# A change to a kernel

A Trainium2 kernel in Tile. Each change is traced through the code before it is run; then its result is given, and at the end why.

## The inputs

From the reference program:

~~~python
D_MODEL = 1024
BATCH = 1
SEQ = 1024
DEPTH = 1
DEC_BATCH = 1
DEC_SEQ = 64
PAST_LEN = 1024
CHUNK = 64
N_PREV_CHUNKS = 8
BAND_PAST = N_PREV_CHUNKS * CHUNK
BAND = BAND_PAST + CHUNK
HEAD_DIM = 64
H_A = 8
H_B = 8
WIDTH_A = H_A * HEAD_DIM
WIDTH_B = H_B * HEAD_DIM
MIX_WIDTH = WIDTH_A + WIDTH_B
IN_COLS = 3 * WIDTH_A + 3 * WIDTH_B + H_B
REL_CLIP = 128
Q_BLOCK = 128
N_MEM = 256
H_M = 4
HEAD_DIM_M = D_MODEL // H_M
D_FF = 2816
CONV_W = 3
EPS = 1e-6
kernel_name = "hybrid_chunk_band_fox_stream_step"
_drawn_inputs = setup_inputs
def setup_inputs(seed: int = 0) -> dict:
    key = jax.random.key(seed)
    ks = jax.random.split(key, 32)
    f32 = jnp.float32
    L = DEPTH
    la = min(BAND_PAST, PAST_LEN)
    def nrm(k, shape, scale=1.0):
        return jax.random.normal(k, shape, f32) * scale
    def gain(k, shape):
        return 1.0 + 0.1 * nrm(k, shape)
    return {
        'x_prompt': nrm(ks[0], (BATCH, SEQ, D_MODEL)),
        'x_sample': nrm(ks[1], (DEC_BATCH, DEC_SEQ, D_MODEL)),
        'cache_a_k': nrm(ks[2], (L, DEC_BATCH, la, H_A, HEAD_DIM)),
        'cache_a_v': nrm(ks[3], (L, DEC_BATCH, la, H_A, HEAD_DIM)),
        'cache_b_k': nrm(ks[4], (L, DEC_BATCH, PAST_LEN, H_B, HEAD_DIM)),
        'cache_b_v': nrm(ks[5], (L, DEC_BATCH, PAST_LEN, H_B, HEAD_DIM)),
        'cache_b_logf': jax.nn.log_sigmoid(3.0 + nrm(ks[6], (L, DEC_BATCH, PAST_LEN, H_B))),
        'cache_mem_k': nrm(ks[7], (L, DEC_BATCH, N_MEM, H_M, HEAD_DIM_M)),
        'cache_mem_v': nrm(ks[8], (L, DEC_BATCH, N_MEM, H_M, HEAD_DIM_M)),
        'state_conv': nrm(ks[9], (L, DEC_BATCH, CONV_W - 1, D_FF)),
        'mem_prompt': nrm(ks[10], (BATCH, N_MEM, D_MODEL)),
        'w_in': nrm(ks[11], (L, D_MODEL, IN_COLS), D_MODEL ** -0.5),
        'b_f': 3.0 + 0.1 * nrm(ks[12], (L, H_B)),
        'g_qa': gain(ks[13], (L, HEAD_DIM)),
        'g_ka': gain(ks[14], (L, HEAD_DIM)),
        'rel_bias': nrm(ks[15], (L, H_A, 2 * REL_CLIP + 1), 0.1),
        'g_qb': gain(ks[16], (L, HEAD_DIM)),
        'g_kb': gain(ks[17], (L, HEAD_DIM)),
        'w_o': nrm(ks[18], (L, MIX_WIDTH, D_MODEL), MIX_WIDTH ** -0.5),
        'g_norm1': gain(ks[19], (L, D_MODEL)),
        'g_norm2': gain(ks[20], (L, D_MODEL)),
        'g_mem': gain(ks[21], (L, D_MODEL)),
        'w_mq': nrm(ks[22], (L, D_MODEL, D_MODEL), D_MODEL ** -0.5),
        'w_mkv': nrm(ks[23], (L, D_MODEL, 2 * D_MODEL), D_MODEL ** -0.5),
        'g_mq': gain(ks[24], (L, HEAD_DIM_M)),
        'g_mk': gain(ks[25], (L, HEAD_DIM_M)),
        'w_mo': nrm(ks[26], (L, D_MODEL, D_MODEL), D_MODEL ** -0.5),
        'g_norm3': gain(ks[27], (L, D_MODEL)),
        'w_up': nrm(ks[28], (L, D_MODEL, 2 * D_FF), D_MODEL ** -0.5),
        'w_conv': nrm(ks[29], (L, CONV_W, D_FF), CONV_W ** -0.5),
        'b_conv': nrm(ks[30], (L, D_FF), 0.02),
        'w_down': nrm(ks[31], (L, D_FF, D_MODEL), D_FF ** -0.5),
    }
def setup_inputs(seed=0):
    import zlib
    import numpy as np
    out = dict(_drawn_inputs(seed))
    spreads = {}
    factors = {'cache_b_logf': 2.864,
     'g_qa': 7.228,
     'rel_bias': 8.0,
     'g_norm2': 4.99,
     'g_mq': 4.36,
     'b_conv': 5.477}
    for name, (base, spread) in spreads.items():
        noise = np.random.default_rng([zlib.crc32(name.encode()), seed]).standard_normal(out[name].shape)
        drawn = base * np.exp(spread * noise) if base else spread * noise
        out[name] = __import__('jax').numpy.asarray(drawn.astype(out[name].dtype))
    for name, factor in factors.items():
        out[name] = (out[name] * factor).astype(out[name].dtype)
    return out
~~~

## The kernel

This version passes the check below. Parts that the changes do not touch are left out, as marked.

~~~python
from contextlib import ExitStack
import concourse.bass as bass
import concourse.tile as tile
from concourse import mybir
from concourse._compat import with_exitstack
F32 = mybir.dt.float32
F32R = mybir.dt.float32r
ACT = mybir.ActivationFunctionType
ALU = mybir.AluOpType
AX = mybir.AxisListType
PSUM = bass.MemoryType.PSUM
DRAM = bass.MemoryType.DRAM
P = 128
T = 1024
S = 64
N = T + S
D = 1024
KT = 8
# ... lines 19 to 27 left out
EPS = 1e-6
NEG = -1e30
BIG = 3e38
SPLIT = ((0, 0), (0, 1), (1, 0))
CHUNKS = ((0, 384), (384, 384), (768, 320))
H, Q = N // 2, N // 4
ROWS = (0, 4, 1, 5, 2, 6, 3, 7)
NG = NF // 2
@with_exitstack
def hybrid_step(ctx: ExitStack, tc: tile.TileContext, i: dict, o: dict):
    nc = tc.nc
    act, dve, pool, pe = nc.scalar, nc.vector, nc.gpsimd, nc.tensor
    def f32(ap):
        return ap.bitcast(F32)
    act.preload_act_table_set("natural_log_exp_and_others")
    const = ctx.enter_context(tc.tile_pool(name="const", bufs=1, side="left"))
    dram = ctx.enter_context(tc.tile_pool(name="dram", bufs=1, space=DRAM))
    ident = const.tile([P, P], F32, name="ident")
    pool.memset(ident, 0.0)
    pool.affine_select(out=ident, in_=ident, compare_op=ALU.not_equal, fill=1.0, base=0,
# ... lines 48 to 57 left out
    rows = dram.tile([8, S, 769], F32, name="rows")
    negc = dram.tile([8, T], F32, name="negc")
    negs = dram.tile([8, N], F32, name="negs")
    def rsq(pl, ms, out, n, rows=P):
        y = pl.tile([rows, n], F32, name="rsq_y", bufs=3)
        a = pl.tile([rows, n], F32, name="rsq_a", bufs=3)
        act.activation(y, ms, ACT.Ln)
        act.activation(y, y, ACT.Exp, scale=-0.5)
        dve.tensor_tensor(a, ms, y, op=ALU.mult)
# ... lines 67 to 83 left out
    wk = right.enter_context(tc.tile_pool(name="wk", bufs=1, side="right"))
    heads = ExitStack()
    wa = heads.enter_context(tc.tile_pool(name="wa", bufs=1, side="right"))
    def bank(tag):
        return ps.tile([P, 512], F32, name=tag, bufs=1 if tag in ("tq", "O") else 2)
# ... lines 89 to 91 left out
    wp = weights.enter_context(tc.tile_pool(name="wp", bufs=1, side="left"))
# ... lines 93 to 105 left out
    def split_w(p, k, raw):
        nw = 392 if p == 0 else 384
        hi = wp.tile([P, 392], F32R, name="whi", bufs=12)
        lo = wp.tile([P, 392], F32R, name="wlo", bufs=12)
        act.copy(hi[:, :nw], raw[:, :nw])
        e = dve if p == 0 else pool
        e.tensor_tensor(lo[:, :nw], raw[:, :nw], f32(hi[:, :nw]), op=ALU.subtract)
        return hi, lo
    def split_x(hi, lo, raw, k, e=None):
# ... lines 115 to 118 left out
        dve.scalar_tensor_tensor(lo, raw, gcol[:, 0, k:k + 1], f32(hi), op0=ALU.mult, op1=ALU.subtract)
    def mem_stats():
# ... lines 121 to 124 left out
        dve.tensor_scalar(msum, msum, EPS, None, op0=ALU.add)
        rsq(wk, msum, rmem, 2)
        dve.tensor_scalar(emem, msum, EPS, None, op0=ALU.mult)
    xns = {}
    def load_stats(t, place=None):
        rows = P if t < NT else S
# ... lines 131 to 139 left out
        rows = P if t < NT else S
# ... lines 141 to 144 left out
    def stats_end(t0, t1):
        ms = wk.tile([P, 9], F32, name="ms1", bufs=2)
        n = t1 - t0
        dve.tensor_scalar(ms[:, :n], ssq[:, t0:t1], EPS, None, op0=ALU.add)
        rsq(wk, ms[:, :n], rstd1[:, t0:t1], n)
        dve.tensor_scalar(eps1[:, t0:t1], ms[:, :n], EPS, None, op0=ALU.mult)
# ... lines 151 to 158 left out
    def split_col(c, k, raw, e=None):
        if k % 4 == 0:
            for a, part in enumerate(("hi", "lo")):
# ... lines 162 to 165 left out
    def sample_columns(raw):
        def gain():
            pool.tensor_tensor(raw, raw, gcol[:, 0].rearrange("p (k o) -> p k o", o=1).broadcast_to([P, KT, S]), op=ALU.mult)
        def split():
            xs = sample_place(F32R, "xs")
            sample_x.append(xs)
            act.copy(xs[:, :, 0], raw)
            dve.tensor_tensor(xs[:, :, 1], raw, f32(xs[:, :, 0]), op=ALU.subtract)
# ... lines 174 to 177 left out
    warm = bank("tq")
    for _ in range(WARM):
        pe.transpose(warm[:, :P], ident, ident)
# ... lines 181 to 202 left out
    quad = [bank(tag) for tag in ("tq", "O", "PT", "PT")]
# ... lines 204 to 211 left out
    def stats4(part, st=[]):
        if not part:
            st.append(bank("pj")[:, :8].rearrange("p (t z) -> p t z", z=2))
            for t in range(4):
                pe.matmul(st[0][:, t], quads[0][:, 0, t * P:t * P + P], two, start=True, stop=True)
            return
        ms = wk.tile([P, 9], F32, name="ms1", bufs=2)
        dve.tensor_scalar(ms[:, :4], st[0][:, :, 0], EPS, None, op0=ALU.add)
        rsq(wk, ms[:, :4], rstd1[:, 0:4], 4)
        dve.tensor_scalar(eps1[:, 0:4], ms[:, :4], EPS, None, op0=ALU.mult)
    sq4, raw4, m8, r8 = [], [], {}, {}
    def quad_ev(t):
# ... lines 224 to 227 left out
        act.copy(raw4[0][:, t], quad[t][:, 0:256])
    def quad_mean(n):
        m = m8[n] = wa.tile([P, 2, 4], F32, name="m8", bufs=2)
        c = slice(2 * n, 2 * n + 2)
        dve.tensor_reduce(m.rearrange("p t h -> p (t h)"), sq4[0][:, c].rearrange("p t (h d) -> p (t h) d", h=4), axis=AX.X, op=ALU.add)
# ... lines 233 to 288 left out
    def squares(src, rows):
        sq = wk.tile([P, 256], F32, name="sq", bufs=2)
        act.activation(sq[:rows], src, ACT.Square, scale=0.125)
        return sq
    def qk_norm(p, sq, raw, eps_ap, rows, stored=True, qk=None):
# ... lines 294 to 296 left out
        dve.tensor_reduce(m[:rows], sq[:rows].rearrange("p (h d) -> p h d", h=4), axis=AX.X, op=ALU.add)
# ... lines 298 to 313 left out
    def gained(*items, at_once=False):
        for n, (hi, lo, src, g, rows) in enumerate(items):
# ... lines 316 to 318 left out
            dve.scalar_tensor_tensor(lo, src[rows], g[rows], f32(hi[rows]), op0=ALU.mult, op1=ALU.subtract)
# ... lines 320 to 322 left out
    def weave(main, subs):
        j = 0
        for x, f in enumerate(main):
# ... lines 326 to 331 left out
    def place(main, subs):
        for n, f in enumerate(main):
# ... lines 334 to 337 left out
    def products(p, t):
        nw = 392 if p == 0 else 384
        pj = bank("pj")
        def one(n):
            k, (a, b) = n // 3, SPLIT[n % 3]
# ... lines 343 to 346 left out
    class Block:
# ... lines 348 to 353 left out
        def early_v(self):
# ... lines 355 to 358 left out
            dve.scalar_tensor_tensor(g.v[:, j, :, 1], src, rstd1[:, t:t + 1], f32(g.v[:, j, :, 0]), op0=ALU.mult, op1=ALU.subtract)
# ... lines 360 to 362 left out
        def evict(self, pj):
            self.raw = wa.tile([P, 392], F32, name="qkraw", bufs=2)
            act.copy(self.raw, pj[:, :392])
        def parts(self):
            t = self.t
            self.sq = squares(self.raw[:, 0:256], P)
# ... lines 369 to 371 left out
        def norm(self):
# ... lines 373 to 375 left out
            self.qk, self.k = qk_norm(0, self.sq, self.raw, eps1[:, t:t + 1], P, qk=g.qk[:, j])
            dve.tensor_copy(g.v[:, j, :, 0], self.vf)
            dve.tensor_tensor(g.v[:, j, :, 1], self.vf, f32(g.v[:, j, :, 0]), op=ALU.subtract)
        def turn(self):
# ... lines 380 to 387 left out
            tq = bank(self.tag).rearrange("p (a b) -> p a b", a=4)
            if g.q is None:
                g.q = wa.tile([P, 2, 256], F32R, name="q", bufs=2)
            for h in range(4):
                pe.transpose(tq[:, h], self.qk[:, h].rearrange("p a d -> p (a d)"), ident)
# ... lines 393 to 395 left out
    def group_turn(p, g):
        kind = p // 4
        tq = bank("tq")
        for n in range(4):
            pe.transpose(tq[:, n * P:n * P + P], g.qk[:, n % 2, n // 2 * 2:n // 2 * 2 + 2].rearrange("p h d -> p (h d)"), ident)
# ... lines 401 to 404 left out
        for h in range(2):
            dve.scalar_tensor_tensor(g.k[HALF[h], h, 1], keys[HALF[h]], gd[HALF[h], kind, 1:2], f32(g.k[HALF[h], h, 0]), op0=ALU.mult, op1=ALU.subtract)
# ... lines 407 to 409 left out
        for h in range(2):
            dve.scalar_tensor_tensor(g.q[HALF[1 - h], h], queries[HALF[h]], gd[HALF[h], kind, 0:1], f32(g.q[HALF[h], h]), op0=ALU.mult, op1=ALU.subtract)
    def proj(p, t, pj):
# ... lines 413 to 416 left out
        act.copy(raw, pj[:, 0:256])
        sq = squares(pj[:, 0:256], P)
# ... lines 419 to 421 left out
        def norm():
            nonlocal qk, kflat
            g.qk = g.qk or wa.tile([P, 2, 4, 64], F32, name="qk", bufs=2)
            qk, kflat = qk_norm(p, sq, raw, eps1[:, t:t + 1], P, p >= 4 or t >= 4, g.qk[:, j])
            dve.tensor_copy(g.v[:, j, :, 0], vf)
            dve.tensor_tensor(g.v[:, j, :, 1], vf, f32(g.v[:, j, :, 0]), op=ALU.subtract)
# ... lines 428 to 439 left out
    def proj_sample(p, subs):
        nw = 392 if p == 0 else 384
        pj = bank("pj")
# ... lines 443 to 446 left out
        act.copy(sm[:, :nw], pj[S:, :nw])
        dve.tensor_tensor(sm[:, :nw], pj[:S, :nw], sm[:, :nw], op=ALU.add)
        sq = squares(sm[:, 0:256], S)
# ... lines 450 to 454 left out
        def norm():
            nonlocal qk, ko
            qk, ko = qk_norm(p, sq, sm, eps1[:S, 8:9], S)
# ... lines 458 to 466 left out
    def forget():
# ... lines 468 to 474 left out
        def logs():
# ... lines 476 to 478 left out
            dve.scalar_tensor_tensor(c, u, -1.0, z, op0=ALU.add, op1=ALU.subtract)
# ... lines 480 to 482 left out
            dve.tensor_tensor(z, z, c, op=ALU.subtract)
            dve.scalar_tensor_tensor(lf.rearrange("p t h -> p (t h)"), fl, 0.0, z, op0=ALU.min, op1=ALU.subtract)
            nc.sync.dma_start(o["logf"][0:T].rearrange("(t p) h -> p t h", p=P), lf[:, 0:NT])
            nc.sync.dma_start(o["logf"][T:N], lf[:S, NT])
        def turned(c0):
# ... lines 488 to 490 left out
            tp = bank("tq").rearrange("p (a b) -> p a b", a=4)
            n = min(4, 9 - c0)
            for t in range(c0, c0 + n):
                pe.transpose(tp[:8, t - c0], lf[:, t], ident)
# ... lines 495 to 510 left out
        def back(n):
            tp = bank("tq").rearrange("p (a b) -> p a b", a=4)
            tf = tp.rearrange("p a b -> p (a b)")
            if n == T:
                for t in range(NT):
                    pe.transpose(tf[:, t * 8:t * 8 + 8], cs[:8, t * P:(t + 1) * P], ident[:8, :8])
                dve.tensor_copy(ctok.rearrange("p t h -> p (t h)"), tf[:, 0:64])
            else:
                pe.transpose(tf[:S, 0:8], cs[:8, T:N], ident[:8, :8])
                ev = tf[:S, 0:8].rearrange("p (q two) -> p q two", two=2)
                dve.tensor_copy(stok[0:S], ev[:, :, 0])
                act.copy(stok[S:P], ev[:, :, 1])
# ... lines 523 to 541 left out
    def key_parts(p, w0, t, bank_only):
# ... lines 543 to 545 left out
        for first in range(1 if bank_only else 9 - n):
            cost, parts, x = 0, [], 0
            while x < n:
# ... lines 549 to 551 left out
                parts.append(((first + x) * P, where[x], m * P))
                cost += max(2, m)
                x += m
            if best is None or cost < best[0]:
                best = cost, first * P, parts
        return best[1:]
    class Attn:
        def __init__(self, p, g, h):
            self.p, self.g, self.h = p, g, h
            self.lo = max(0, 2 * g - 4) if p < 4 else 0
# ... lines 562 to 567 left out
        def score(self, j, sp=None):
# ... lines 569 to 583 left out
                sp = ps.tile([P, 2, 512], F32, name="S", bufs=1).rearrange("p a b -> p (a b)")
            q = groups[p, g].q[:, h, j * P:(j + 1) * P]
            off, parts = key_parts(p, w0, t, bank_only)
            for a, k0, m in parts:
# ... lines 588 to 596 left out
        def values(self):
            (a0, a1), (b0, b1) = self.window(0), self.window(1)
            blocks = list(range(a0, b1 + 1))
            self.full = [b for b in blocks if b0 <= b <= a1]
            self.last = blocks[-1]
            self.pts = {}
            r = []
            chunks = [blocks[c:c + 4] for c in range(0, len(blocks), 4)]
            for n, ch in enumerate(chunks):
                r += [lambda ch=ch: self.turn(ch, 0), lambda ch=ch: self.turn(ch, 1)]
                if n:
                    r.append(lambda ch=chunks[n - 1]: self.sum(ch))
            return r + [lambda ch=chunks[-1]: self.sum(ch)]
        def turn(self, ch, j):
            if ch[0] not in self.pts:
                hi = wk.tile([P, 4, 2, P], F32R, name="pth", bufs=2)
                lo = wk.tile([P, 4, 2, P], F32R, name="ptl", bufs=2)
                for b in ch:
                    self.pts[b] = (hi, lo, b - ch[0])
            hi, lo, _ = self.pts[ch[0]]
# ... lines 617 to 621 left out
            pt = bank("PT").rearrange("p (a b) -> p a b", a=4)
            for b in bl:
                pe.transpose(pt[:, b - ch[0]], self.s[j][:, (b - w0) * P:(b - w0 + 1) * P], ident)
            act.copy(hi[:, f:f + n, j], pt[:, f:f + n])
            dve.tensor_tensor(lo[:, f:f + n, j], pt[:, f:f + n], f32(hi[:, f:f + n, j]), op=ALU.subtract)
        def sum(self, ch):
            p, g, h = self.p, self.g, self.h
            (a0, a1), (b0, b1) = self.window(0), self.window(1)
            first = ch[0] <= self.full[0] <= ch[-1]
            if first:
                self.op = bank("O")[:, :256].rearrange("p (a b) -> p a b", a=2)
            op = self.op
            steps = [(b, m) for b in sorted(ch, key=lambda b: (b in self.full, b)) for m in range(2)]
            if first:
                steps.sort(key=lambda x: x != (self.full[0], 0))
            for b, m in steps:
                cols = slice(0 if b <= a1 else 1, 2 if b >= b0 else 1)
                v = groups[p, b // 2].v[:, b % 2, h].rearrange("p a d -> p (a d)")
                x = self.pts[b][2]
                r = 64 if m and b not in self.full else P
                pe.matmul(op[:r, cols], v[:, :r], self.pts[b][m][:, x, cols], start=first and (b, m) == steps[0], stop=ch[-1] == self.last and (b, m) == steps[-1])
            if ch[-1] != self.last:
                return
            if h == 0:
                mixes[p, g] = wa.tile([P, 256], F32, name="mix", bufs=2)
            mix = mixes[p, g]
            tmp = wa.tile([64, 256], F32, name="otmp", bufs=2)
            of = op.rearrange("p a b -> p (a b)")
            act.copy(tmp, of[64:])
            dve.tensor_tensor(mix[h * 64:(h + 1) * 64], of[:64], tmp, op=ALU.add)
            if h == 1:
                nc.sync.dma_start(mixd[p, :, g * 256:(g + 1) * 256], mix)
# ... lines 654 to 661 left out
        first = held[:]
# ... lines 663 to 672 left out
    QUARTERS = ("hi", "lo")
# ... lines 674 to 684 left out
    def split_wm(n, y):
# ... lines 686 to 688 left out
        hi, lo = (t[:, c] for t in wm[n, z])
        raw = raw_of[n, z][:, c]
        act.copy(hi, raw)
        (dve if n or y % 2 else pool).tensor_tensor(lo, raw, f32(hi), op=ALU.subtract)
    def mem_piece(n, t, c):
        if c == 0:
            mpj[n, t] = bank("pj")
        for m in range(6 * c, 6 * c + 6):
            k, (a, b) = m // 3, SPLIT[m % 3]
# ... lines 698 to 710 left out
            sp = ps.tile([P, 2, 512], F32, name="S", bufs=1)
# ... lines 712 to 720 left out
    opening = {
# ... lines 722 to 727 left out
        6: [(0, lambda: B[5].evict(mains[5])), (0, V[0][0]), (0, V[0][1]), (1, B[4].parts), (2, V[1][0]), (2, V[1][1]), (2, B[4].norm),
            (3, V[0][2]), (4, U(2, 0)), (4, B[5].parts), (5, V[1][2]), (5, B[5].norm), (6, U(2, 1)), (7, B[4].turn)],
        7: [(0, lambda: B[6].evict(mains[6])), (1, V[2][0]), (2, V[2][1]), (2, lambda: xsraw.append(load_x(4, 0))), (2, B[6].parts),
            (3, V[3][0]), (3, B[5].turn), (3, lambda: load_stats(8)), (4, V[3][1]), (4, B[6].norm), (5, V[2][2]), (6, sample_split[0]), (6, sample_split[1]),
            (7, V[3][2])],
        8: [(0, lambda: B[7].evict(mains[7])), (0, lambda: units[4].score(0)), (2, B[7].parts), (3, B[6].turn), (4, lambda: units[4].score(1)),
# ... lines 734 to 791 left out
    mp = left.enter_context(tc.tile_pool(name="mp", bufs=1, side="left"))
# ... lines 793 to 800 left out
    def mem_end(n, t):
        pj = mpj.pop((n, t))[:, :256]
        if n == 7:
            kv = wk.tile([P, 256], F32, name="sq", bufs=2)
# ... lines 805 to 809 left out
        if n < 4:
            ms = mp.tile([P, 1], F32, name="mms", bufs=2)
            r = mp.tile([P, 1], F32, name="mr", bufs=2)
            sq = wk.tile([P, 256], F32, name="sq", bufs=2)
            act.activation(sq, pj, ACT.Square, scale=1.0 / 16, accum_out=ms)
            dve.tensor_scalar(ms, ms, emem[:, t:t + 1], None, op0=ALU.add)
            rsq(mp, ms, r, 1)
# ... lines 817 to 827 left out
    def mem_turn(n, t):
        kv = kvs.pop((n, t))
        if n < 4:
            tq = bank("PT").rearrange("p (a b) -> p a b", a=4)
            for c in range(2):
                pe.transpose(tq[:, c], kv[:, c * P:(c + 1) * P], ident)
# ... lines 834 to 836 left out
    class Sample:
# ... lines 838 to 842 left out
        def load(self):
            p = self.p
            self.early = SAMPLES.index(p) < 4
            self.pl = mp if self.early else mq
            self.qd = self.pl.tile([S, 4, 64], F32, name="sqd", bufs=3 if self.early else 4)
            nc.sync.dma_start(self.qd.rearrange("t h d -> t (h d)"), sqk[p])
            self.vraw = self.pl.tile([S, 2, 64], F32, name="svn", bufs=3 if self.early else 4)
            nc.sync.dma_start(self.vraw.rearrange("t h d -> t (h d)"), sv[p])
            self.k = self.pl.tile([P, self.ctx], F32, name="kraw", bufs=3 if self.early else 4)
# ... lines 852 to 854 left out
            for c in range(self.nc):
                raw = self.pl.tile([P, 4, 2, 64], F32, name="vraw", bufs=6 if self.early else 4)
# ... lines 857 to 867 left out
        def prep(self):
            p = self.p
            tq = bank("tq").rearrange("p (a b) -> p a b", a=4)
            for x in range(2):
                pe.transpose(tq[:, x, :S], self.qd[:, 2 * x:2 * x + 2].rearrange("t h d -> t (h d)"), ident[:S, :S])
            self.z = zeroed[self.early][SAMPLES.index(p) % 2]
            self.kn = self.pl.tile([P, S], F32, name="skn", bufs=2)
# ... lines 875 to 885 left out
        def score(self):
            n, b = self.ctx, self.s
            mx = wk.tile([P, 2], F32, name="smx", bufs=2)
            sp = ps.tile([P, 2, 512], F32, name="S", bufs=1)
            sn = bank("tq").rearrange("p (a b) -> p a b", a=4)
# ... lines 891 to 906 left out
        def turn(self, c):
# ... lines 908 to 911 left out
            pt = bank("PT").rearrange("p (a b) -> p a b", a=4)
            t = wk.tile([P, 4, 2, P], F32, name=("pth", "ptl")[c % 2], bufs=2)[:, :, 0]
            for x in range(n):
                pe.transpose(pt[:rows_, x], self.s[:, (4 * c + x) * P:(4 * c + x) * P + rows_], ident)
            if c % 2:
                dve.tensor_copy(t[:rows_, :n], pt[:rows_, :n])
            else:
                act.copy(t[:rows_, :n], pt[:rows_, :n])
            self.pt[c] = t
        def sum(self, c):
            last = c == self.nc
            if c == 0:
                self.op = ps.tile([P, 2, P], F32, name="O", bufs=1)[:, 0]
            rows_, n = (S, 1) if last else (P, 4)
            v = self.vraw.rearrange("p (o h) d -> p o h d", o=1) if last else self.v[c]
            for x in range(n):
                pe.matmul(self.op, self.pt[c][:rows_, x], v[:rows_, x].rearrange("p h d -> p (h d)"),
                          start=c == 0 and x == 0, stop=last)
            if last:
                self.u = wk.tile([P, 64], F32, name="su", bufs=2)
                for h in range(2):
                    r = slice(h * S, h * S + S)
                    act.activation(self.u[r], self.op[r, h * S:h * S + S], ACT.Copy, scale=self.r[r])
        def out(self):
            tq = bank("PT").rearrange("p (a b) -> p a b", a=4)
            pe.transpose(tq[:64, 0], self.u, ident)
            for h in range(2):
                act.copy(smix[h * 64:(h + 1) * 64, self.p], tq[:64, 0, h * S:(h + 1) * S])
    units = [(n, t) for n in range(8) for t in range(2)]
    line = []
    for u, (n, t) in enumerate(units):
# ... lines 943 to 960 left out
    def zeros(pl):
        r = [pl.tile([P, 2, S], F32, name=f"sq{x}") for x in range(2)]
# ... lines 963 to 981 left out
    srcs = [i[n][m][:, 4 * c:4 * c + 4] for n, ms in (("w_o", range(8)), ("w_mq", range(8)), ("w_mo", ROWS), ("w_mo", ROWS)) for m in ms for c in range(2)]
    class Stream:
        def __init__(self, pl):
            self.pl, self.raws, self.tiles, self.n = pl, early_raws, {}, 0
        def fetch(self):
            while len(self.raws) < 3 and self.n + len(self.raws) < len(srcs):
                raw = self.pl.tile([P, 4, P], F32, name="raw", bufs=3)
                nc.sync.dma_start(raw, srcs[self.n + len(self.raws)])
                self.raws.append(raw)
        def upto(self, n):
            while self.n < min(n, len(srcs)):
                raw = self.raws.pop(0)
                hi = self.pl.tile([P, 4, P], F32R, name="hi", bufs=4)
                lo = self.pl.tile([P, 4, P], F32R, name="lo", bufs=4)
                act.copy(hi, raw)
                (dve if self.n >= 48 else pool).tensor_tensor(lo, raw, f32(hi), op=ALU.subtract)
                self.tiles[self.n] = hi, lo
# ... lines 999 to 1003 left out
    def gemm(out, j, x, chunk, end, apart=False):
        c0, cn = chunk
        def piece(k, terms=SPLIT):
            w = stream.tiles[j + k // 4]
            for a, b in terms:
                pe.matmul(out()[:, :cn], w[a][:, k % 4], x[b][k][:, c0:c0 + cn], start=k == 0 and (a, b) == SPLIT[0],
                          stop=k == KT - 1 and (a, b) == SPLIT[2])
            if end and k % 4 == 3:
                stream.done(j + k // 4)
        if apart:
            return [lambda k=k, t=t: piece(k, t) for t in (SPLIT[:2], SPLIT[2:]) for k in range(KT)]
        return [lambda k=k: piece(k) for k in range(KT)]
    class Product:
# ... lines 1017 to 1019 left out
        def out(self):
            if self.t is None:
                self.t = bank(self.tag)
            return self.t
    mixr = []
    first = [Product(2 * m, mixr, c, c == 2, apart=c == 0) for m, c in ((0, 0), (0, 1))]
    def parts(pl, name):
        return [[pl.tile([P, N + 4], F32R, name=f"{name}{x}{k}")[:, :N] for k in range(KT)] for x in range(2)]
    def open_left():
        nonlocal stream
        left.close()
        stream = Stream(late_left.enter_context(tc.tile_pool(name="wr", bufs=1, side="left")))
# ... lines 1032 to 1034 left out
        mixr.extend(parts(ha, "a"))
        raws = dict(enumerate(early_mix))
        def place_of(n):
            c0, cn = CHUNKS[n // KT]
            return n % KT, slice(c0, min(c0 + cn, T))
# ... lines 1040 to 1045 left out
        def split_mix(n):
            k, c = place_of(n)
            hi, lo = (mixr[z][k][:, c] for z in range(2))
            act.copy(hi, raws[n])
            dve.tensor_tensor(lo, raws[n], f32(hi), op=ALU.subtract)
# ... lines 1051 to 1074 left out
    for x in range(len(samples) + 1):
# ... lines 1076 to 1082 left out
        if x + 3 < len(samples):
            samples[x + 3].load()
        if x in (5, 6):
            load_early(x - 5)
        new, fin = [], []
        if cur:
            new = [cur.score]
        if nxt:
            fin = [nxt.prep]
        subs = new[:1] + old[:2] + new[1:] + old[2:-1] + fin[:1] + old[-1:] + fin[1:]
        main = line[:PER[x]]
        del line[:PER[x]]
        if ha and x == left_at:
            pieces = first[0].pieces
            subs = new[:1] + old[:2] + split[0][:1] + new[1:] + split[0][1:2]
            subs += [lambda: stream.upto(1)] + old[2:-1] + split[0][2:4] + [lambda: stream.upto(2)]
            subs += [pieces[0], split[0][4], pieces[1], split[0][5]] + old[-1:] + [pieces[2], split[0][6], pieces[3], split[0][7]]
        elif ha:
            main = pieces[4:] + [f for two in zip(split[1], first[1].pieces) for f in two]
            subs = [lambda: stream.upto(4)] + subs
        weave(main, subs)
        if cur:
            c = cur.nc
            old = [lambda z=z, u=cur: u.turn(z) for z in range(2)] + [lambda u=cur: u.sum(0)]
            old += ([lambda u=cur: u.turn(2), lambda u=cur: u.sum(1)] if c == 2 else [])
            old += [lambda u=cur, c=c: u.sum(c), cur.out]
    for f in split[2]:
        f()
    for k in range(KT):
        act.copy(mixr[0][k][:, T:N], smix[:, k])
        dve.tensor_tensor(mixr[1][k][:, T:N], smix[:, k], f32(mixr[0][k][:, T:N]), op=ALU.subtract)
    rest.close()
    right.close()
    x1d = dram.tile([8, P, N], F32, name="x1d")
    xd = dram.tile([8, P, N], F32, name="x2d")
    hb = ctx.enter_context(tc.tile_pool(name="hb", bufs=1, side="right"))
    pl = ctx.enter_context(tc.tile_pool(name="pl", bufs=1, side="right"))
    ones = hb.tile([P, P], F32, name="ones")
    dve.memset(ones, 1.0)
    queries = ExitStack()
    hq = queries.enter_context(tc.tile_pool(name="hq", bufs=1, side="right"))
    BUFS = {"qhi": 2, "qlo": 2, "kvraw": 2, "s": 3}
    def tmp(tag, shape):
        if tag in ("vSh", "vSl"):
            return pl.tile([P, 2, Q], F32R, name=tag)[:, :, :shape[2]]
        return pl.tile(shape, F32R, name=tag, bufs=BUFS.get(tag, 1))
    def row(tag, n=384):
        shape = [P, 2, 384] if tag in ("qhi", "qlo", "sq", "pth", "ptl") else [P, 2, Q if tag in ("vSh", "vSl") else 256]
        return f32(tmp(tag, shape)).rearrange("p a b -> p (a b)")[:, :n]
    deferred = []
    def take():
        r = deferred[:]
        deferred.clear()
        return r
    def project(j, x, order, firsts, res, out, nxt, gi, accs, after):
        acc = [row(tag) for tag in accs]
        for n, (m, c) in enumerate(order):
            c0, cn = CHUNKS[c]
            xr = row(("qhi", "pth", "qhi", "ptl", "sq")[n % 5], 768)
            xr, xo = xr[:, 0:cn], xr[:, 384:384 + cn]
            if firsts and n == 0:
                xr = early_x
            else:
                nc.sync.dma_start(xr, res[m, :, c0:c0 + cn])
            if n < len(firsts):
                g = firsts[n]
            else:
                g = Product(j + 2 * m, x, c, c == 2, "PT" if firsts and n < 4 else "pj")
            yield g
            g = g.t[:, :cn]
            dve.tensor_tensor(xo, g, xr, op=ALU.add)
            nc.sync.dma_start(out[m, :, c0:c0 + cn], xo)
            hi, lo = (nxt[z][m][:, c0:c0 + cn] for z in range(2))
            act.activation(hi, xo, ACT.Copy, scale=gcol[:, gi, m:m + 1])
            dve.scalar_tensor_tensor(lo, xo, gcol[:, gi, m:m + 1], f32(hi), op0=ALU.mult, op1=ALU.subtract)
            if m == 0:
                act.activation(acc[c][:, :cn], xo, ACT.Square, scale=1.0 / 32)
            else:
                sq = row("qlo", cn)
                act.activation(sq, xo, ACT.Square, scale=1.0 / 32)
# ... lines 1163 to 1179 stand in the diff
    gq = hb.tile([P, 2], F32, name="gq")
    nc.sync.dma_start(gq, i["g_mq"])
    dve.tensor_scalar(gq, gq, 1.0 / 16, None, op0=ALU.mult)
    mixes.close()
    halves_ = ExitStack()
    fp = late_left.enter_context(tc.tile_pool(name="fp", bufs=1, side="left", reuse_waits="tile"))
    gp_ = halves_.enter_context(tc.tile_pool(name="gp", bufs=1, side="left", reuse_waits="tile"))
    def half_row(n, dt=F32R):
        return fp.tile([P, H], dt, name=f"f{n}")[:, :H]
    oT = [[[half_row(8 * p + k) if z == 0 else gp_.tile([P, H], F32R, name=f"g{8 * p + k}")[:, :H] for k in range(KT)] for p in range(2)]
          for z in range(2)]
    kv, kvraw = {}, {}
    def kv_src(h, what):
        if what[0] == "k":
            return (kmd if what[1] == "P" else i["cmk"])[h].rearrange("d p t -> p d t")
        return (vmd if what[1] == "P" else i["cmv"])[:, :, h * 256:(h + 1) * 256].rearrange("b p d -> p b d")
    def load_kv(h, what):
        kvraw[h, what] = f32(tmp("kvraw", [P, 2, 256]))
        nc.sync.dma_start(kvraw[h, what], kv_src(h, what))
    def split_kv(h, what):
        raw = kvraw.pop((h, what))
        kv[h, what] = [tmp(what + x, [P, 2, 256]) for x in "hl"]
        act.copy(kv[h, what][0], raw)
        pool.tensor_tensor(kv[h, what][1], raw, f32(kv[h, what][0]), op=ALU.subtract)
    class Mem:
        def __init__(self, h, c):
            self.h, self.c = h, c
            self.c0, self.cn = CHUNKS[c]
            self.rows = [min(P, self.cn - t * P) for t in range(3)]
            self.parts = [(0, 384, "P")] if c < 2 else [(0, 256, "P"), (256, 320, "S")]
        def query(self):
            self.q = [tmp(x, [P, 2, 384]) for x in ("qhi", "qlo")]
            self.sq = f32(tmp("sq", [P, 2, 384]))
            h, cn = self.h, self.cn
            r = []
            for d in range(2):
                g = Product(16 + 4 * h + 2 * d, h2, self.c, self.c == 2)
                def end(d=d, g=g):
                    g = g.t[:, :cn]
                    act.activation(self.q[0][:, d, :cn], g, ACT.Copy, scale=gq[:, d:d + 1])
                    dve.scalar_tensor_tensor(self.q[1][:, d, :cn], g, gq[:, d:d + 1], f32(self.q[0][:, d, :cn]),
                                             op0=ALU.mult, op1=ALU.subtract)
                    act.activation(self.sq[:, d, :cn], g, ACT.Square, scale=1.0 / 16)
                    if d:
                        pool.tensor_tensor(self.sq[:, 0, :cn], self.sq[:, 0, :cn], self.sq[:, 1, :cn], op=ALU.add)
# ... lines 1225 to 1241 stand in the diff
                self.sp = ps.tile([P, 2, 512], F32, name="S", bufs=1)
                self.s, self.sps = {}, {}
            sp = self.sp[:, t, :256] if t < 2 else bank("O")[:, :256]
            rows = self.rows[t]
            k = kv[self.h, "k" + (self.parts[-1][2] if t == 2 else "P")]
            n = 0
            for d in range(2):
                for a, b in SPLIT:
                    pe.matmul(sp[:rows], self.q[a][:, d, t * P:t * P + rows], k[b][:, d], start=n == 0, stop=n == 5)
                    n += 1
            self.sps[t] = sp
            self.mx = getattr(self, "mx", None) or {}
            mx = self.mx[t] = pl.tile([P, 1], F32, name="mx", bufs=4)
            dve.tensor_reduce(mx[:rows], sp[:rows], axis=AX.X, op=ALU.max)
        def soft(self, t):
            rows, mx, sp = self.rows[t], self.mx[t], self.sps[t]
            sm = pl.tile([P, 1], F32, name="sm", bufs=4)
            s = self.s[t] = f32(tmp("s", [P, 256]))
            r = self.r[:rows, t:t + 1]
            dve.tensor_scalar(mx[:rows], mx[:rows], r, -1.0, op0=ALU.mult, op1=ALU.mult)
            act.activation(s[:rows], sp[:rows], ACT.Exp, bias=mx[:rows], scale=r, accum_out=sm[:rows])
            dve.reciprocal(sm[:rows], sm[:rows])
            pool.tensor_scalar(s[:rows], s[:rows], sm[:rows], 1.0, op0=ALU.mult, op1=ALU.mult)
        def turn(self, t):
            if t == 0:
                self.pts = [bank("PT") for _ in range(2)]
                self.p2 = [tmp(x, [P, 2, 384]) for x in ("pth", "ptl")]
            rows, cn = self.rows[t], self.cn
            for b in range(2):
                pe.transpose(self.pts[b][:, t * P:t * P + rows], self.s[t][:rows, b * P:(b + 1) * P], ident[:rows, :rows])
# ... lines 1272 to 1287 stand in the diff
                    hi, lo = (oT[z][x][2 * self.h + d][:, a - z * H:b - z * H] for x in range(2))
                    act.copy(hi, op[:, a - self.c0:b - self.c0])
                    dve.tensor_tensor(lo, op[:, a - self.c0:b - self.c0], f32(hi), op=ALU.subtract)
    def attending(u, v):
        r = []
        if v:
            r += [(0, lambda: v.value(0)), (1, lambda: v.value(1))]
        if u:
            r += [(2, lambda: u.score(0)), (4, lambda: u.score(1)), (5, u.norm), (6, lambda: u.score(2)),
                  (8, lambda: u.soft(0)), (8, lambda: u.soft(1)), (9, lambda: u.soft(2)),
                  (11, lambda: u.turn(0)), (12, lambda: u.turn(1)), (13, lambda: u.turn(2))]
        return r
    mems = [Mem(h, c) for h in range(4) for c in range(3)]
    KINDS = ("kP", "vP", "kS", "vS")
    kinds = [(h, w) for h in range(4) for w in KINDS]
    load_kv(0, "kP")
    load_kv(0, "vP")
    for n, u in enumerate(mems):
        h, c = u.h, u.c
        a, b = (mems[n - 1] if n else None), (mems[n - 2] if n > 1 else None)
        subs = attending(a, b) + take()
        def move(h, what):
            split_kv(h, what)
            x = kinds.index((h, what)) + 2
            if x < len(kinds):
                load_kv(*kinds[x])
        if c == 0:
            subs.append((8, lambda: move(h, "kP")))
        elif c == 1:
            subs += [(5, lambda: move(h, "vP")), (14, lambda: move(h, "kS"))]
        else:
            subs.append((8, lambda: move(h, "vS")))
        place(u.query(), subs)
    queries.close()
    hr = ctx.enter_context(tc.tile_pool(name="hr", bufs=1, side="right", reuse_waits="tile"))
    PLACES = ("11", "21", "12", "22")
    def wide_rows(b, p, dt=F32R):
        return hr.tile([P, 4, H], dt, name=f"h{b}{p}")
    h3 = {b: [wide_rows(b, p) for p in range(2)] for b in PLACES[:2]}
    accs, rs = [None, None], [None, None]
    g3 = [gcol[:, 2, m:m + 1] for m in range(KT)]
    def halves(ap):
        return ap.rearrange("p (z q) -> p z q", z=2)
    def both(w):
        return w[:, :, :Q]
    def like(ap, src):
        return ap if len(src.shape) == 2 else halves(ap)
    def long_row(tag):
        return row(tag, 768)[:, :H]
    def evict_mo(m, z, q0, q1, src, x):
        x = x[:, q0:q1]
        dve.tensor_tensor(like(x, src), src, like(x, src), op=ALU.add)
        nc.sync.dma_start(xd[m, :, z * H + q0:z * H + q1], x)
        if m == ROWS[0]:
            if accs[z] is None:
                accs[z] = long_row(("sq", "pth")[z])
            act.activation(accs[z][:, q0:q1], x, ACT.Square, scale=1.0 / 32)
        else:
            sq = long_row("qlo")[:, :q1 - q0]
            act.activation(sq, x, ACT.Square, scale=1.0 / 32)
            (dve if z and m == ROWS[-1] else pool).tensor_tensor(accs[z][:, q0:q1], accs[z][:, q0:q1], sq, op=ALU.add)
    def two_parts(hi, lo, t, e=None):
        act.copy(hi, t)
        (e or dve).tensor_tensor(lo, t, f32(hi), op=ALU.subtract)
    def gained_parts(m, hi, lo, x):
        act.activation(hi, x, ACT.Copy, scale=g3[m])
        dve.scalar_tensor_tensor(lo, x, g3[m], f32(hi), op0=ALU.mult, op1=ALU.subtract)
    def quarter_of(b, j):
        return h3[b][0][:, j], h3[b][1][:, j]
    last = attending(mems[-1], mems[-2])
    for w, m in enumerate(ROWS):
        x = long_row("qhi")
        nc.sync.dma_start(x, x1d[m, :, 0:H])
        for q in range(2):
            n = 2 * w + q
            g = Product(32 + 2 * w, oT[0], (q * Q, Q), q == 1)
            subs = [(at - 8 * n, f) for at, f in last if 0 <= at - 8 * n < 8] + take()
            if n == 2:
                subs += [(0, lambda: mems[-1].value(0)), (1, lambda: mems[-1].value(1))]
            place(g.pieces, subs)
# ... lines 1368 to 1383 left out
    def norm3(z):
        w = wides.take()
        for q in range(2):
            pe.matmul(w[:, q, :Q], ones, accs[z][:, q * Q:q * Q + Q], start=True, stop=True)
        a, y = (long_row("qlo") for _ in range(2))
        rs[z] = long_row(("ptl", "sq")[z])
        dve.tensor_scalar(halves(a), both(w), EPS, None, op0=ALU.add)
# ... lines 1391 to 1396 left out
    CHAIN = {"M1": "X", "M6": "X", "M7": "X", "M4": "X", "M2": "T", "M5": "Z", "M3": "Z"}
    order = [(n, x) for n in range(NF) for x in ("M1", "M2", "M6", "M5", "M7", "M3", "M4")]
    def stream_place(tag):
        return stream.pl.tile([P, 4, P], F32 if tag == "raw" else F32R, name=tag, bufs=3 if tag == "raw" else 4).rearrange("p k c -> p (k c)")
    def flat(tag):
        if tag in ("vSh", "vSl"):
            return pl.tile([P, 2, Q], F32R, name=tag).rearrange("p a b -> p (a b)")[:, :512]
        return tmp(tag, [P, 2, 256]).rearrange("p a b -> p (a b)")
    raws = Slots([lambda: f32(flat("kvraw"))] * 2 + [lambda: stream_place("raw")] * 3 + [lambda x=x: f32(flat(x)) for x in ("vSh", "vSl")])
    parts_ = Slots([lambda x=x: (flat(x + "h"), flat(x + "l")) for x in ("kP", "vP", "kS")]
                   + [lambda: (stream_place("hi"), stream_place("lo"))] * 4)
# ... lines 1408 to 1418 left out
    def prepare(g):
# ... lines 1420 to 1424 left out
        if what == "M6":
            dve.tensor_tensor(a21, a21, a22, op=ALU.add)
            dve.tensor_tensor(a11, a21, a11, op=ALU.subtract)
        if what == "M7":
            dve.tensor_tensor(a21, a22, a11, op=ALU.subtract)
        if what == "M3":
            dve.tensor_tensor(a12, a12, a11, op=ALU.subtract)
            raws.give(a11)
        hi, lo = ops[n, what] = parts_.take()
        two_parts(hi, lo, src)
# ... lines 1435 to 1443 left out
    def product(key, what, a, k, rights, begin, end):
# ... lines 1445 to 1449 left out
        for z in range(2):
            for j in range(k):
                for x, (p, b) in enumerate(SPLIT):
# ... lines 1453 to 1460 left out
    def t_sums(m, x):
        j = m % 4
        if m < 4:
            t = t12[j] = f32(pl.tile([P, 2, Q], F32R, name=("vSh", "vSl")[j % 2])).rearrange("p a b -> p (a b)")
            dve.scalar_tensor_tensor(t, x, g3[m], told[j], op0=ALU.mult, op1=ALU.subtract)
            two_parts(*quarter_of("12", j), t)
        else:
            t = t12[j]
            dve.scalar_tensor_tensor(t, x, g3[m], t, op0=ALU.mult, op1=ALU.subtract)
            two_parts(*tsum["M6"][j], t)
            gained_parts(m, *quarter_of("22", j), x)
            dve.tensor_tensor(told[j], t, told[j], op=ALU.subtract)
            dve.tensor_tensor(told[4 + j], told[4 + j], t, op=ALU.subtract)
    for w_, m in enumerate(ROWS):
        nc.sync.dma_start(told[m], xd[m, :, 0:H])
        act.mul(told[m], told[m], g3[m])
    for n, m in enumerate(ROWS):
# ... lines 1478 to 1497 left out
    def t4_parts():
        tsum["M4"] = []
        for j in range(4):
            lo = row_part("pth") if j == 0 else half_row(3 + j)
            tsum["M4"].append((half_row(j), lo))
# ... lines 1503 to 1512 left out
    def add(out, w, t, op=ALU.add):
        dve.tensor_tensor(halves(out), both(w), halves(t), op=op)
# ... lines 1515 to 1564 left out
    def finish(n, what, w):
        gate, is_gate = gates[n // 2], n % 2 == 0
        if what in ("M1", "M5", "M6"):
            kept[n, what] = temps.take()
            act.copy(halves(kept[n, what]), both(w))
# ... lines 1570 to 1584 left out
    for g, (n, what) in enumerate(order):
# ... lines 1586 to 1598 left out
    DOWN = ("M2", "M1", "M5", "M3", "M6", "M7", "M4")
    steps = [(what, f) for what in DOWN for f in range(NG)]
# ... lines 1601 to 1607 left out
    acts = {b: freed[NG * x:NG * x + NG] for x, b in enumerate(("B21", "B11", "B12", "B22"))}
# ... lines 1609 to 1614 left out
    sums = [row("qlo", 768)[:, :512], row("qlo", 768)[:, :512]] + [row(x, 768)[:, :512] for x in ("pth", "ptl", "sq")]
    sums += [f32(flat(x)) for x in ("vSh", "vSl", "vPh", "vPl", "kSh", "kSl")]
    raws = Slots([lambda: f32(flat("kvraw"))] * 2 + [lambda: stream_place("raw")] * 3)
    parts_ = Slots([lambda: (stream_place("hi"), stream_place("lo"))] * 4 + [lambda: (flat("kPh"), flat("kPl"))])
    NEEDS = {"M2": ("A12",), "M1": ("A11",), "M5": ("A21", "A22"), "M3": ("A11", "A12"), "M6": (), "M7": ("A22",), "M4": ("A22",)}
    loads = [(s, a) for s, (what, f) in enumerate(steps) for a in NEEDS[what] if a != "A21"]
# ... lines 1621 to 1625 left out
    def load_a():
        while loads:
            s, a = loads[0]
            f = steps[s][1]
# ... lines 1630 to 1638 left out
    summed = []
    def sum_down(s):
        if s >= len(steps):
            return
        assert s == len(summed)
        what, f = steps[s]
        S = sums[f]
        a = {x: downs.pop((s, x)) for x in NEEDS[what]}
        summed.append(a)
        b11, b12, b21, b22_ = (acts[b][f] for b in ("B11", "B12", "B21", "B22"))
        for which, out, x, y in (("M5", S, S, a.get("A22")), ("M5", b12, b12, b11), ("M3", S, S, a.get("A11")), ("M3", a.get("A12"), a.get("A12"), S),
                                 ("M6", b22_, b22_, b12), ("M7", a.get("A22"), a.get("A22"), S), ("M7", b11, b22_, b11), ("M4", b21, b21, b22_)):
            if which == what:
                tc.keep_in_program_order(dve.tensor_tensor(out, x, y, op=ALU.add if which == "M5" and y is not b11 else ALU.subtract))
        for x in ("A22",) if what == "M5" else ("A11",) if what == "M3" else ():
            raws.give(a.pop(x))
    def prepare_down(s):
        if s >= len(steps):
            return
        what, f = steps[s]
        S = sums[f]
        a = summed[s]
# ... lines 1661 to 1671 left out
    def finish_down(what, m, w):
        k, z = {"M2": (m, 0), "M1": (m, 0), "M5": (m + 4, 1), "M3": (m, 1), "M6": (m, 1), "M7": (m + 4, 1), "M4": (m + 4, 0)}[what]
        dst = y_of(k, z)
        if what == "M1":
            p = y_of(m + 4, 0)
            act.copy(halves(p), both(w))
# ... lines 1678 to 1710 left out
    for s, (what, f) in enumerate(steps):
# ... lines 1712 to 1727 left out
        for m in range(4):
            two = [(x, z) for x in ((s,) if f < NG - 2 else (s, s + 1)) for z in range(2)]
            for x, z in sorted(two, key=lambda v: v[1]) if m == 3 and what == "M4" else two:
                la, ra = down_ops[x]
                first, final = steps[x][1] == 0, steps[x][1] == NG - 1
                if True:
                    for y, (p, b) in enumerate(SPLIT):
# ... lines 1735 to 1754 left out
def arrange(tc, end):
# ... lines 1756 to 1761 left out
    def cells(t, offset, dims, dram):
# ... lines 1763 to 1765 left out
        part, first = (0, offset) if dram else divmod(offset, row)
# ... lines 1767 to 1772 left out
        if bass.MemoryType.PSUM in str(t.space):
            return {(t.name, 0, 0)}
        grain = 64 if dram else 1 if row <= 128 else 8
        parts = (0,) if dram else range(part // 32, (part + dims[0][1] - 1) // 32 + 1)
        return {(t.name, h, c) for h in parts for q in starts for c in range(q // grain, (q + run - 1) // grain + 1)}
# ... lines 1778 to 1820 left out
        n, before, starts, olds, mine, cols, rows, psum, reads, writes = len(nodes), set(), set(), set(), set(), 1, 1, False, [], []
        for args, to in ((ins.ins, reads), (ins.outs, writes)):
# ... lines 1823 to 1879 left out
    for n, (x, (olds, _)) in enumerate(zip(nodes, held)):
        x[2].update(m for t in olds for m in touched[t])
        x[3].difference_update(x[2] | {n})
    after, missing, ready = [[] for _ in nodes], [len(x[2]) + len(x[3]) for x in nodes], [0.0] * len(nodes)
# ... lines 1884 to 1901 left out
    for n, x in enumerate(nodes):
# ... lines 1903 to 1906 left out
    for n, x in enumerate(missing):
# ... lines 1908 to 1956 left out
def _pack(x):
# ... lines 1958 to 1962 left out
    parts = []
    for p in range(8):
        base = 0 if p < 4 else 1536
        c = (p % 4) * 128
        parts.append(np.concatenate([w[:, :, base + s * 512 + c:base + s * 512 + c + 128] for s in range(3)], -1))
    r["w0"] = np.concatenate([parts[0], w[:, :, 3072:]], -1)
    r["w1"] = np.stack(parts[1:])
# ... lines 1970 to 2027 left out
~~~

## The check

Each version is built for the chip and then run in the instruction-level simulator with its race detector on. The run must end, and the outputs must be finite and agree with the reference within bounds. A version can fail by a data race, a semaphore race, a deadlock, NaN or inf, wrong values, a read of memory that it has not written, or a refusal by the build. The simulator fills memory that was never written with NaN and refuses most reads of bytes that still belong to an earlier tile. Tile gives a tile its slot at its first write; tiles of one tag take their slots in the order in which the code first writes them, while other ready work may be reordered; a deadlock over slots is found when the kernel is built.

## Change 1, to the kernel above

~~~diff
--- before.py
+++ after.py
@@ -1163,17 +1163,23 @@
                 pool.tensor_tensor(acc[c][:, :cn], acc[c][:, :cn], sq, op=ALU.add)
             if m == KT - 1:
                 deferred.append((4, lambda c=c: after(c, acc[c])))
+    def summed(sq, rows, out):
+        st = bank("PT").rearrange("p (t d) -> p t d", d=P)
+        for t, n in enumerate(rows):
+            pe.transpose(st[:n, t], sq[:, t * P:t * P + n], ident)
+        whole = sum(n == P for n in rows)
+        dve.tensor_reduce(out[:, :whole], st[:, :whole], axis=AX.X, op=ALU.add)
+        if whole < len(rows):
+            dve.tensor_reduce(out[:rows[-1], whole:], st[:rows[-1], whole:len(rows)], axis=AX.X, op=ALU.add)
     ORDER = [(0, 0), (0, 1), (1, 0), (0, 2), (1, 1), (1, 2)] + [(m, c) for m in range(2, 8) for c in range(3)]
     e2 = hb.tile([P, 9], F32, name="e2")
     dve.memset(e2, 1.0)
     h2 = [[t[:, k] for k in range(KT)] for t in (hq.tile([P, KT, N], F32R, name=x) for x in ("hhi", "hlo"))]
     def after_o(c, acc):
         c0, cn = CHUNKS[c]
-        st = bank("PT").rearrange("p (t z) -> p t z", z=2)
-        for t in range(3):
-            rows = min(P, cn - t * P)
-            pe.matmul(st[:rows, t], acc[:, t * P:t * P + rows], ones[:, 0:2], start=True, stop=True)
-            dve.tensor_scalar(e2[:rows, 3 * c + t:3 * c + t + 1], st[:rows, t, 0:1], EPS, EPS, op0=ALU.add, op1=ALU.mult)
+        e = e2[:, 3 * c:3 * c + 3]
+        summed(acc, [min(P, cn - t * P) for t in range(3)], e)
+        dve.tensor_scalar(e, e, EPS, EPS, op0=ALU.add, op1=ALU.mult)
     for n, g in enumerate(project(0, mixr, ORDER, first, i["xT"], x1d, h2, 1, ("kSh", "kSl", "vSh"), after_o)):
         if n > 1:
             place(g.pieces, take())
@@ -1225,17 +1231,12 @@
                 r += g.pieces[:-1] + [lambda g=g, end=end: (g.pieces[-1](), end())]
             return r
         def norm(self):
-            st = bank("PT").rearrange("p (t z) -> p t z", z=2)
             ms = pl.tile([P, 3], F32, name="ms", bufs=2)
             self.r = pl.tile([P, 3], F32, name="r", bufs=2)
-            for t, rows in enumerate(self.rows):
-                pe.matmul(st[:rows, t], self.sq[:, 0, t * P:t * P + rows], ones[:, 0:2], start=True, stop=True)
             if self.rows[2] < P:
                 dve.memset(ms, 1.0)
-                dve.tensor_tensor(ms[:, 0:2], st[:, 0:2, 0], e2[:, 3 * self.c:3 * self.c + 2], op=ALU.add)
-                dve.tensor_tensor(ms[:S, 2:3], st[:S, 2, 0:1], e2[:S, 8:9], op=ALU.add)
-            else:
-                dve.tensor_tensor(ms, st[:, 0:3, 0], e2[:, 3 * self.c:3 * self.c + 3], op=ALU.add)
+            summed(self.sq[:, 0], self.rows, ms)
+            dve.tensor_tensor(ms, ms, e2[:, 3 * self.c:3 * self.c + 3], op=ALU.add)
             rsq(pl, ms, self.r, 3)
         def score(self, t):
             if t == 0:
@@ -1272,16 +1273,22 @@
             if t == 2:
                 for b in range(2):
                     act.copy(self.p2[0][:, b, :cn], self.pts[b][:, :cn])
-                    dve.tensor_tensor(self.p2[1][:, b, :cn], self.pts[b][:, :cn], f32(self.p2[0][:, b, :cn]), op=ALU.subtract)
+                    for a0, a1, which in self.parts:
+                        lo = self.p2[1][:, b, a0:a1] if which == "P" else self.p2[0][:, b, a1:a1 + S]
+                        dve.tensor_tensor(lo, self.pts[b][:, a0:a1], f32(self.p2[0][:, b, a0:a1]), op=ALU.subtract)
         def value(self, d):
             op = bank(("O", "tq")[d])
             for a0, a1, which in self.parts:
                 v = kv[self.h, "v" + which]
-                n = 0
-                for b in range(2):
-                    for x, y in SPLIT:
-                        pe.matmul(op[:, a0:a1], v[x][:, b, d * P:(d + 1) * P], self.p2[y][:, b, a0:a1], start=n == 0, stop=n == 5)
-                        n += 1
+                terms = SPLIT if which == "P" else ((0, 0), (1, 0))
+                steps = [(b, x, y) for b in range(2) for x, y in terms]
+                for b, x, y in steps:
+                    a2 = a1 if which == "P" or x else a1 + S
+                    pe.matmul(op[:, a0:a2], v[x][:, b, d * P:(d + 1) * P], self.p2[y][:, b, a0:a2], start=(b, x, y) == steps[0], stop=(b, x, y) == steps[-1])
+                if which == "S":
+                    low = pl.tile([P, S], F32, name="low")
+                    act.copy(low, op[:, a1:a1 + S])
+                    dve.tensor_tensor(op[:, a0:a1], op[:, a0:a1], low, op=ALU.add)
             for z in range(2):
                 a, b = max(self.c0, z * H), min(self.c0 + self.cn, z * H + H)
                 if a < b:
~~~

### Trace

**Step 1: the hunks in order.**
- Hunk 1a adds `summed(sq, rows, out)`: one "PT" bank viewed [128, 4, 128], up to three transposes against `ident`, and one or two `tensor_reduce` calls.
- Hunk 1b: `after_o` replaces its matmuls with `ones` by `summed` into three columns of `e2`, then one `tensor_scalar` on all 128 partitions.
- Hunk 2: `Mem.norm` uses `summed` into `ms`, then one add with `e2` over [128, 3].
- Hunk 3a: `Mem.turn` stores the sample part's low half in `p2[0]` columns 320:384 (tag "pth") instead of in "ptl".
- Hunk 3b: `Mem.value` uses wider products for the sample part, a new tile `low` (pool `pl`, 256 bytes per partition), and a DVE add into the "O" or "tq" bank.

**Step 2: shapes in `summed`.** `bank("PT")` is [128, 512] F32, so d = 128 gives four 512-byte pieces and the bank is exactly filled. For c = 0 the rows are [128, 128, 128]. At t = 0, `sq[:, 0:128]` goes to `st[:128, 0]`; at t = 2, `sq[:, 256:384]` goes to `st[:128, 2]`. For c = 2, cn = 320 and the rows are [128, 128, 64]: at t = 2, `sq[:, 256:320]` is [128, 64] and its output is `st[:64, 2]`, [64, 128]. The contraction runs over 128 input partitions, so the full `ident` has the right size. Then `whole` is 3 or 2. The reduces are [128, 3, 128] to [128, 3], or [128, 2, 128] to [128, 2] plus [64, 1, 128] to `out[:64, 2:]`, [64, 1]. The unwritten region `st[64:, 2]` is not read. Piece 3 is never read either.

**Step 3: is the sum the same?** `ones` summed over the partitions of column n. The transpose puts that column on partition n, with its 128 values along the free axis, and X sums them. Each transpose's start flag may clear the bank's bits, but the Trainium skill's PSUM page says `first_mm` clears bits and not data, and nothing accumulates here. VectorE may read PSUM, and each reduce has a single PSUM input. All operands are F32.

**Step 4: names.** Could `sum` or `summed` be shadowed? `def sum` appears only as a method of `Attn` and `Sample`, and class scope does not reach a nested function, so the builtin is used. Yet `summed = []` later rebinds the same local of `hybrid_step`. The callers are `after_o` and `Mem.norm`. The last `norm` is `mems[-1]`'s, at place 5 of `last`, which runs in the `ROWS` loop at n = 0, before the rebinding. The last `after_o` comes from `deferred` after item (7, 2) and is taken by `attending(a, b) + take()` at n = 0 of `mems`. Both precede the list, and `sum_down` wants only the list. This closes by order of execution in Python.

**Step 5: `e2`.** `dve.memset(e2, 1.0)` writes all nine columns. For c = 0, `summed` fills columns 0:3 and the in-place `(x + EPS) * EPS` follows. For c = 2, column 8 gets partitions 0:64, while 64:128 stay at 1.0 and become about 1e-6. Does that reach a result? `norm` adds it to the 1.0 from `dve.memset(ms, 1.0)`, so the root is taken of about 1.000001. `soft` reads `self.r[:rows, t:t + 1]` with rows = 64, so those partitions are not used. No zero and no NaN arises.

**Step 6: what `norm` reads.** `self.sq[:, 0, :cn]` is written by the Square activation for d = 0 and by the pool add at d = 1, both over cn columns. `summed` reads 384 columns for c < 2 and 320 for c = 2. `ms` is fully written by the reduce when whole = 3 and by the memset otherwise. Accumulators in `after_o` use "kSh", "kSl" and "vSh", with cn columns written. `move(h, "kS")` comes first at n = 1, place 14, while the last `after_o` is at n = 0. The old tiles are read before their tags are taken again.

**Step 7: "PT" slots.** `norm` took one "PT" bank before and takes one now, at place 5; `turn(0)` takes two at place 11 and reads them by place 13. The reduces free `st` without needing any later bank, so no circle arises.

**Step 8: `turn`, sample part.** At c = 2, `act.copy` writes `p2[0][:, b, 0:320]`. For "P", lo is `p2[1][:, b, 0:256]`. For "S", a1 = 320 and lo is `p2[0][:, b, 320:384]`, computed as `pts[b][:, 256:320]` minus the high half. This fits in 384 and overlaps no input. For c = 0 the single part 0:384 gives the old instruction. The output is F32R, as the product's operand wants.

**Step 9: `value`, by hand for c = 2.** "P": six products into `op[:, 0:256]`, as before. "S": the steps are (0,0,0), (0,1,0), (1,0,0), (1,1,0). With x = 0, a2 = 384 and columns 256:384 are read from `p2[0]`; with x = 1, a2 = 320. The first step starts over 256:384 and covers both groups of columns. Columns 256:320 collect v_hi·p_hi + v_lo·p_hi over both b, and 320:384 collect v_hi·p_lo. These are the three terms of SPLIT. `p2[1][:, b, 256:320]` is no longer written; is it still read? y is 0 in both sample terms, so no.

**Step 10: flags.** The "S" start clears the bits of the whole bank, but columns 0:256 are already complete and keep their data. The product with the stop writes 256:320 only, so no product that writes 320:384 carries one. The PSUM page states that `last_mm` acts like no flag; the bits are set by the first product, and the second b adds.

**Step 11: the fold.** `act.copy(low, op[:, 320:384])` reads [128, 64]. The DVE add then takes one PSUM input and one SBUF input and writes F32 to PSUM: legal, since the page forbids only a second tensor input from PSUM. ACT and DVE share the bank, but Tile orders engine pairs on one bank. The final copies read `op[:, 0:320]` after the add, through the dependency on `op`. `low` has one slot: `value(1)` writes it after `value(0)`'s add has read it, and that add waits only on its own bank and on the copy into `low`. `score(2)` takes "O" later in code order, after `value(0)`'s evictions. Nothing circles.

**Step 12: space.** `low` adds 256 bytes per partition to `pl`, which stays open to the end. Visible large parts while projecting: `a` rows 16 × 4368 = 69888, `hq` 69632, `wr` 11 × 2048 = 22528. In `pl`: the 3072-byte tags 7 × 3072 = 21504, kvraw 4096, s 3072, kv halves 6 × 2048 + 2 × 2176 = 16640. The sum is 207360. `ident` and `ones` add 1024, giving 208384; with `low`, 208640, against about 212992. About 4.3 KiB remains for small tiles and any early loads, whose lines are partly left out. The total cannot be finished, nor can the feed-forward phase's.

**Step 13: weighing.** No access was found that is unwritten, unordered or illegal. The riskiest new access is the widened read `p2[0][:, b, 256:384]`, closed by `self.p2[0][:, b, a1:a1 + S]` written for both b in `turn(2)`. The remaining doubt is the 256 bytes of space, with some doubt over the unseen `arrange`. The forecast is that this version will pass.

Verdict before the run: it passes the check (chance of passing: 87 in 100).

### Result

The version passed the check. It also gave the right result on a Trainium2 chip.

## Why change 1 passed

A near version was refused by the build:

~~~text
AssertionError: tensor_tensor: in0 and in1 cannot both be in PSUM; an instruction reads at most one non-scalar input from PSUM (copy one to SBUF first)
  line 1325, in hybrid_step: place(u.query(), subs)
  line 337, in place: g()
  line 1299, in <lambda>: r += [(0, lambda: v.value(0)), (1, lambda: v.value(1))]
  line 1289, in value: dve.tensor_tensor(op[:, a0:a1], op[:, a0:a1], op[:, a1:a1 + S], op=ALU.add)
~~~

From that version to this one:

~~~diff
--- before.py
+++ after.py
@@ -1287,5 +1287,7 @@
                     pe.matmul(op[:, a0:a2], v[x][:, b, d * P:(d + 1) * P], self.p2[y][:, b, a0:a2], start=(b, x, y) == steps[0], stop=(b, x, y) == steps[-1])
                 if which == "S":
-                    dve.tensor_tensor(op[:, a0:a1], op[:, a0:a1], op[:, a1:a1 + S], op=ALU.add)
+                    low = pl.tile([P, S], F32, name="low")
+                    act.copy(low, op[:, a1:a1 + S])
+                    dve.tensor_tensor(op[:, a0:a1], op[:, a0:a1], low, op=ALU.add)
             for z in range(2):
                 a, b = max(self.c0, z * H), min(self.c0 + self.cn, z * H + H)
~~~

The easiest place to break was the fold at the end of the sample part in `Mem.value`. The widened products leave two partial results in one PSUM bank: `op[:, 256:320]` holds the terms with the high half of the probabilities, and `op[:, 320:384]` holds `v` high times the low half. Both versions add them on VectorE.

The near version did that with `dve.tensor_tensor(op[:, a0:a1], op[:, a0:a1], op[:, a1:a1 + S], op=ALU.add)`. The build refused it: "in0 and in1 cannot both be in PSUM". The PSUM skill page gives the same rule for the chip, where the second such input would be read as zeros without an error.

This version first runs `act.copy(low, op[:, a1:a1 + S])`, with `low` taken from the SBUF pool `pl`. The add therefore has one PSUM input and one SBUF input, and its F32 output may go to PSUM.

The operands of the products also hold. `turn(2)` writes `self.p2[0][:, b, a1:a1 + S]` for both `b` before `value` reads up to column 384. The first sample product starts over 256:384, and columns 0:256 keep their data, since `first_mm` clears bits only. The check and the chip run both gave right results.

The trace in hindsight. The forecast was right. Step 11 decided it: it tested the DVE add for its PSUM inputs and found one, with `low` in SBUF, which is exactly what separates this version from the refused one. Steps 8 to 10 closed the operand columns and the flags. Recounted, with each `a` row padded to 4384 bytes: the space sum in step 12 is 207616, not 207360, then 208896 with `ident`, `ones` and `low`, against about 212,800, so about 3,900 bytes remain for the small tiles. That step could not be finished because lines are left out; the build that passed settles that the 256 bytes fit in both phases. The doubt over the unseen `arrange` is settled for this version as well.

To carry over. When a change packs two partial results into one PSUM tile and then adds them on VectorE, check that at most one tensor input of the add lies in PSUM, and that the other was copied to SBUF first.
